# A change to a kernel

A Trainium2 kernel in raw Bass. Each change is traced through the code before it is run; then its result is given, and at the end why.

## The inputs

From the reference program:

~~~python
D_MODEL = 1024
BATCH = 1
SEQ = 1024
DEPTH = 1
DEC_BATCH = 8
DEC_SEQ = 16
PAST_LEN = 1024
CHUNK = 64
A_PAST_CHUNKS = 8
A_BAND = A_PAST_CHUNKS + 1
A_REACH = A_PAST_CHUNKS * CHUNK
N_HEADS_A = 8
HEAD_DIM_A = 64
WIDTH_A = N_HEADS_A * HEAD_DIM_A
REL_CLIP = 128
N_HEADS_B = 4
HEAD_DIM_B = 128
WIDTH_B = N_HEADS_B * HEAD_DIM_B
CONV_W = 4
B_CONV_DIM = 3 * WIDTH_B
N_HEADS_X = 4
HEAD_DIM_X = D_MODEL // N_HEADS_X
N_MEM = 256
D_FF = 2816
EPS = 1e-6
OFF_A = 0
OFF_B = OFF_A + 3 * WIDTH_A
OFF_Z = OFF_B + B_CONV_DIM
OFF_BETA = OFF_Z + WIDTH_B
OFF_DECAY = OFF_BETA + N_HEADS_B
OFF_GATE = OFF_DECAY + N_HEADS_B
N_IN = OFF_GATE + 2 * D_MODEL
kernel_name = 'hybrid_stream_band_attn_gated_delta_step'
~~~

The reference program's inputs, by name, type and shape:

~~~text
x_prompt: float32 [1, 1024, 1024]
x_sample: float32 [8, 16, 1024]
cache_a_k: float32 [1, 8, 512, 8, 64]
cache_a_v: float32 [1, 8, 512, 8, 64]
state_b_conv: float32 [1, 8, 3, 1536]
state_b_s: float32 [1, 8, 4, 128, 128]
cache_mem_k: float32 [1, 8, 256, 4, 256]
cache_mem_v: float32 [1, 8, 256, 4, 256]
mem_prompt: float32 [1, 256, 1024]
ffn1_norm: float32 [1, 1024]
ffn1_w_gate: float32 [1, 1024, 2816]
ffn1_w_up: float32 [1, 1024, 2816]
ffn1_w_down: float32 [1, 2816, 1024]
mix_norm: float32 [1, 1024]
w_in: float32 [1, 1024, 5640]
a_rel_bias: float32 [1, 8, 257]
b_conv_w: float32 [1, 4, 1536]
b_a_log: float32 [1, 4]
b_dt_bias: float32 [1, 4]
b_out_norm: float32 [1, 128]
w_branch_a: float32 [1, 512, 1024]
w_branch_b: float32 [1, 512, 1024]
w_mix_out: float32 [1, 1024, 1024]
xattn_norm: float32 [1, 1024]
mem_norm: float32 [1, 1024]
xattn_wq: float32 [1, 1024, 1024]
xattn_wk: float32 [1, 1024, 1024]
xattn_wv: float32 [1, 1024, 1024]
xattn_wo: float32 [1, 1024, 1024]
ffn2_norm: float32 [1, 1024]
ffn2_w_gate: float32 [1, 1024, 2816]
ffn2_w_up: float32 [1, 1024, 2816]
ffn2_w_down: float32 [1, 2816, 1024]
final_norm: float32 [1024]
~~~

## The kernel

This version passes the check below. Parts that the changes do not touch are left out, as marked.

~~~python
from contextlib import ExitStack
import numpy as np
import concourse.bass as bass
from concourse import mybir
F32 = mybir.dt.float32
F32R = mybir.dt.float32r
ALU = mybir.AluOpType
ACT = mybir.ActivationFunctionType
AX_X = mybir.AxisListType.X
P = 128
D = 1024
KD = D // P
SEQ = 1024
DB, DS = 8, 16
T = SEQ + DB * DS
# ... lines 16 to 19 left out
HA, DHA, REACH, REL = 8, 64, 512, 128
HB, DHB, CW = 4, 128, 4
HX, DHX, NMEM = 4, 256, 256
WIN = REACH + P
# ... lines 24 to 29 left out
RING = 3
# ... lines 31 to 33 left out
        self.sem = ctx.enter_context(nc.semaphore(name))
        self.base = 0
    def at(self, k):
        return self.base + k
# ... lines 38 to 42 left out
    same = sharing(j, turn)
    at = same.index(j)
# ... lines 45 to 72 left out
def split_units(pool, k, turns, jobs, norm=None):
    turn = len(jobs)
    def one(i, j):
        s, same = slot(j, turn), sharing(j, turn)
# ... lines 77 to 79 left out
        pool.wait_ge(k.raw_landed[s].sem, k.raw_landed[s].at(16 * len(same) * i + 16 * (same.index(j) + 1)))
# ... lines 81 to 107 left out
        for i, (wh, wl, xh, xl) in enumerate(tiles):
# ... lines 109 to 118 left out
class Filler:
    PIECES = 3 * KD
    def __init__(self, main, units, plan, ahead=0):
        self.main, self.units, self.plan, self.ahead = main, units, plan, ahead
        self.count = 3 * units
        assert sum(plan) == self.count * self.PIECES, sum(plan)
    def jobs(self):
        return tuple(3 * (u + 1) for u in range(self.main + self.units))
    def products(self, k, pe, i, place, xh, xl):
        turn, per_turn = self.main + self.units, 3 * (self.main + self.units)
        first = sum(self.plan[:place])
        for m in range(first, first + self.plan[place]):
            g, r = 3 * self.main + m // self.PIECES, m % self.PIECES
            u, n, part, c = g // 3, g % 3, r // KD, r % KD
            if r == 0:
                if n == 0:
                    pe.wait_ge(k.unit_split.sem, k.unit_split.at(turn * i + (turn * self.ahead + u + 1)))
                pe.wait_ge(k.evacuated.sem, k.evacuated.at(per_turn * i + (per_turn * self.ahead + g + 1)))
            w = (k.w_lo if part == 2 else k.w_hi)[slot(u, turn)]
            mm = pe.matmul(k.ps[g % 2][:, 0:THIRD], w[:, c * P:(c + 1) * P],
                           (xl if part == 1 else xh)[:, c, n * THIRD:(n + 1) * THIRD], start=(r == 0),
                           stop=(r == self.PIECES - 1))
            if r == self.PIECES - 1:
                mm.then_inc(k.dense_done.sem, 1)
    def finished(self, place, places=1):
        a = sum(self.plan[:place])
        b = sum(self.plan[:place + places])
        return [3 * self.main + g for g in range(self.count) if a < (g + 1) * self.PIECES <= b]
def ffn_phase(nc, k, name, norm, x, xh, xl, work, bias_rows=None):
# ... lines 148 to 153 left out
    with nc.Block() as block:
# ... lines 155 to 218 left out
        def _(dve):
# ... lines 220 to 223 left out
            with dve.Fori(0, turns) as i:
                for c in range(2):
                    for n in range(3):
# ... lines 227 to 232 left out
                        dve.tensor_tensor(hid[:, j % 2, :], up, gate[:, n, :], ALU.mult).then_inc(k.hid_made.sem, 1)
# ... lines 234 to 240 left out
                for n in range(3):
                    for d in range(KD):
                        dve.wait_ge(k.dense_done.sem, k.dense_done.at(JOBS * i + (g + 1)))
                        xs = x[:, d, n * THIRD:(n + 1) * THIRD]
                        dve.scalar_tensor_tensor(out=xs, in0=k.ps[g % NPS][:, 0:THIRD], scalar=0.5, in1=xs,
                                                 op0=ALU.mult, op1=ALU.add).then_inc(k.x_added.sem, 1)
# ... lines 247 to 261 left out
class Norm:
# ... lines 263 to 267 left out
        self.rinv = nc.alloc_sbuf_tensor_at(name + "_rinv", [P, 2, cols], F32,
                                            offset=work + 8 * KD * cols if rinv_at is None else rinv_at)
# ... lines 270 to 286 left out
    def root(self, act, n):
# ... lines 288 to 295 left out
        act.activation(r, r, ACT.Exp, scale=-0.5).then_inc(s.nrinv.sem, 1)
# ... lines 297 to 309 left out
    def upper(self, act, n):
        s = self.s
        for h in range(2):
            c = slice(4 * h, 4 * h + 4)
            act.wait_ge(s.nscaled.sem, s.nscaled.at(2 * n + h + 1))
            act.activation(self.hi[:, c, self.cols(n)], self.tmp[:, n % 2, c, :], ACT.Copy).then_inc(s.nhi.sem, 1)
# ... lines 316 to 333 left out
    def vector(self, dve, both=False):
# ... lines 335 to 372 left out
class Core:
    def __init__(self, nc, ctx):
        self.nc, self.ctx, self.tokens, self.next_unit = nc, ctx, [], 0
        self.turn_sizes, self.phase, self.ahead, self.split_ahead = (2 * KD, 6, 7, 4, KD, KD, 2, KD, 6), 0, 0, False
        at = (nc.sbuf_base + 63) // 64 * 64
        self.ones = nc.alloc_sbuf_tensor_at("ones", [P, P], F32, offset=at)
        self.ident = nc.alloc_sbuf_tensor_at("ident", [P, P], F32, offset=at + 512)
# ... lines 380 to 389 left out
        self.psum = ctx.enter_context(nc.psum_tensor("psum", [P, 8, 512], F32))
        self.ps = [self.psum[:, b, :] for b in range(8)]
# ... lines 392 to 400 left out
        self.loaded = self.counter("loaded")
        self.table_loaded, self.rows_made = self.counter("table_loaded"), self.counter("rows_made")
        self.rows_stored = self.counter("rows_stored")
        self.v_turned, self.vn_ready = self.counter("v_turned"), self.counter("vn_ready")
        self.qbd_zero, self.qbd_ready, self.masked = self.counter("qbd_zero"), self.counter("qbd_ready"), self.counter("masked")
        self.scored, self.biased, self.maxed = self.counter("scored"), self.counter("biased"), self.counter("maxed")
        self.exped, self.inverted, self.normed = self.counter("exped"), self.counter("inverted"), self.counter("normed")
# ... lines 408 to 413 stand in the diff
        self.merged, self.gated = self.counter("merged", 2), self.counter("gated")
        self.squared = self.counter("squared")
        self.lned = self.counter("lned")
        self.sq_summed = self.counter("sq_summed")
        self.rooted = self.counter("rooted")
# ... lines 419 to 474 left out
    def counter(self, name, tokens=0):
        s = Counter(self.nc, self.ctx, name)
        if tokens:
            self.tokens.append((s, tokens))
        return s
class BiasRows:
    def __init__(self, nc, k, work):
        self.k, self.far = k, NBIAS - (2 * REL + 1)
        self.rows = nc.alloc_sbuf_tensor_at("bias_rows", [P, HA, NBIAS], F32, offset=work)
# ... lines 484 to 486 left out
    def spread(self, dve):
        dve.wait_ge(self.k.table_loaded.sem, self.k.table_loaded.at(16))
        dve.tensor_copy(self.rows[:, :, 0:self.far], self.rows[:, :, self.far:self.far + 1]
                        .to_broadcast([P, HA, self.far])).then_inc(self.k.rows_made.sem, 1)
    def store(self, act):
        act.wait_ge(self.k.rows_made.sem, self.k.rows_made.at(1))
        act.dma_start(self.k.bias_dram[:, 0:HA * NBIAS], self.rows[:].rearrange("p h m -> p (h m)"))\
# ... lines 494 to 496 left out
def attention_phase(nc, k, make_norm, decay, xh, xl, x, x_to, work):
    at = [work]
    def sb(name, shape):
        t = nc.alloc_sbuf_tensor_at(name, shape, F32, offset=at[0])
# ... lines 501 to 507 stand in the diff
    bias, bias_s = sb("a_bias", [P, 2, WIN]), sb("a_bias_s", [P, REACH + DS])
    nmax, rsum, rinv = sb("a_nmax", [P, 2]), sb("a_rsum", [P, 2]), sb("a_rinv", [P, 2])
    decay.rows = q
    norm = make_norm(at[0])
# ... lines 512 to 528 stand in the diff
            decay.load(sp)
            def store_x():
                for c in range(KD):
                    sp.dma_start(x_to[c], x[:, c, :]).then_inc(k.loaded.sem, 16)
            load_units(sp, k, k.next_unit, PAIRS, 7, then=store_x)
        @block.gpsimd
        def _(pool):
# ... lines 536 to 597 stand in the diff
                for u in range(3):
                    pe.wait_ge(k.unit_split.sem, k.unit_split.at(7 * i + (u + 1)))
                    for n in range(3):
                        g = 3 * u + n
                        pe.wait_ge(k.evacuated.sem, k.evacuated.at(DONE * i + max(g + 1, 2)))
                        tiles = [(k.w_hi[u][:, c * P:(c + 1) * P], k.w_lo[u][:, c * P:(c + 1) * P],
                                  xh[:, c, :], xl[:, c, :]) for c in range(KD)]
                        product(pe, k.ps[g % ND][:, 0:THIRD], tiles, n * THIRD, (n + 1) * THIRD)\
                            .then_inc(k.dense_done.sem, 1)
                pe.wait_ge(k.evacuated.sem, k.evacuated.at(DONE * i + (9 + ND)))
                for t in range(8):
                    mm = pe.transpose(psT[:, t * P:(t + 1) * P], vt[:, t * P:(t + 1) * P], k.ident[:, :])
                mm.then_inc(k.v_turned.sem, 1)
                for b in range(DB):
# ... lines 612 to 630 stand in the diff
            def evacuate(i, g):
                act.wait_ge(k.dense_done.sem, k.dense_done.at(DONE * i + (g + 1)))
                u, n = g // 3 - 3, g % 3
                row, src = stash[:, u % 2, :], k.ps[g % ND]
                if n == 0:
                    act.wait_ge(k.kv_slot[u % 2].sem, k.kv_slot[u % 2].at(32 * i + (16 * (u // 2) + 32)))
                if u == 3:
                    act.activation(row[:, n * THIRD:(n + 1) * THIRD], src[:, 0:THIRD], ACT.Copy)\
                        .then_inc(k.evacuated.sem, 1)
                elif n < 2:
                    act.activation(row[:, CW - 1 + n * THIRD:CW - 1 + (n + 1) * THIRD], src[:, 0:THIRD], ACT.Copy)\
                        .then_inc(k.evacuated.sem, 1)
                else:
                    act.activation(row[:, CW - 1 + 2 * THIRD:PADP], src[:, 0:THIRD - P], ACT.Copy)
# ... lines 645 to 647 left out
                if n == 2:
                    act.wait_ge(k.evacuated.sem, k.evacuated.at(DONE * i + (g + 1 + ND)))
# ... lines 650 to 653 left out
            with act.Fori(0, PAIRS) as i:
                act.wait_ge(k.valued.sem, k.valued.at(STEPS * i + 1))
                loads = []
                for h in range(2):
                    loads.append((bias[:, h, :], shifted[2 * i + h][:, 0:WIN]))
                    for b in range(4):
                        r = 32 * b + 16 * h
                        loads.append((bias_s[r:r + 16, :], shifted[2 * i + h][0:16, 0:REACH + DS]))
                for dst, src in loads:
                    act.dma_start(dst, src).then_inc(k.a_loaded.sem, 16)
                for g in range(9):
                    if g == 3:
                        act.wait_ge(k.kv_stored.sem, k.kv_stored.at(32 * i + 32))
                    act.wait_ge(k.dense_done.sem, k.dense_done.at(DONE * i + (g + 1)))
                    dst = (q, kt, vt)[g // 3][:, (g % 3) * THIRD:(g % 3 + 1) * THIRD]
                    act.activation(dst, k.ps[g % ND][:, 0:THIRD], ACT.Copy,
                                   scale=DHA ** -0.5 if g < 3 else 1.0).then_inc(k.evacuated.sem, 1)
                    if g == 5:
# ... lines 672 to 730 stand in the diff
            act.wait_ge(k.ya_stored.sem, k.ya_stored.at(16 * PAIRS + 16))
            act.wait_ge(k.kv_stored.sem, k.kv_stored.at(32 * PAIRS + 32))
            for b in range(2):
                act.wait_ge(k.kv_slot[b].sem, k.kv_slot[b].at(32 * PAIRS + 32))
        @block.vector
        def _(dve):
            decay.split_weights(dve)
            norm.vector(dve)
# ... lines 739 to 746 stand in the diff
                for h in range(2):
# ... lines 748 to 789 stand in the diff
    decay.done()
# ... lines 791 to 798 stand in the diff
def delta_constants():
    j, i = np.arange(P)[:, None], np.arange(P)[None, :]
    same = j // DS == i // DS
    out = [j <= i, (j <= i) & same, np.where(j <= i, 0, NEG), np.where((j <= i) & same, 0, NEG), same]
    for level in range(7):
        half = 1 << level
        out.append((i // (2 * half) == j // (2 * half)) & (i % (2 * half) >= half) & (j % (2 * half) < half))
    streams = (j // DS) == np.arange(DB)[None, :]
# ... lines 807 to 810 left out
class Decay:
    def __init__(self, nc, k):
        NM = 12
        at = [SBUF_END - 4 * (NM * P + DB) - 3 * 4 * KD * 8 - 32 * 3 - 736 - 3 * 160]
        def sb(name, shape, dt=F32):
            t = nc.alloc_sbuf_tensor_at(name, shape, dt, offset=at[0])
            at[0] += (4 * int(np.prod(shape[1:])) + 31) // 32 * 32
            return t
# ... lines 819 to 828 left out
        self.per = sb("b_per", [P, HB, 5, NT_TILES])
        self.t1, self.t2, self.t3 = (sb(n, [P, HB, NT_TILES]) for n in ("b_t1", "b_t2", "b_t3"))
        self.banks, self.raw, self.sums = (k.ps[7], k.ps[2], k.ps[3]), k.ps[7][:, 400:], k.ps[3]
    def load(self, sp):
        k = self.k
        for dst, src in ((self.consts[:], k.b_consts), (self.w8[:], k.w_beta_decay),
                         (self.rate[:], k.a_log.partition_broadcast(P)), (self.dtb[:], k.dt_bias.partition_broadcast(P)),
                         (self.gn[:], k.b_gain)):
            sp.dma_start(dst, src).then_inc(k.b_loaded.sem, 16)
    def products(self, pe, norm, xh, xl):
        k = self.k
        pe.wait_ge(k.pre_split.sem, k.pre_split.at(2))
        for n in range(3):
            for h in range(2):
                pe.wait_ge(norm.s.nsplit[h].sem, norm.s.nsplit[h].at(n + 1))
            tiles = [(self.w8h[:, c, :], self.w8l[:, c, :], xh[:, c, :], xl[:, c, :]) for c in range(KD)]
            product(pe, self.banks[n][0:8, 0:THIRD], tiles, n * THIRD, (n + 1) * THIRD).then_inc(k.pre_third.sem, 1)
        pe.wait_ge(k.pre_copied.sem, k.pre_copied.at(3))
        for t in range(NT_TILES):
            mm = pe.transpose(self.raw[:, 8 * t:8 * t + 8], self.rows[0:8, t * P:(t + 1) * P], k.ident[0:8, 0:8])
        mm.then_inc(k.pre_pe.sem, 1)
# ... lines 850 to 852 left out
        for dst, m16, m in ((0, self.upto16, self.upto), (64, self.same16, k.ones[:, :])):
# ... lines 854 to 856 left out
    def scalar_before(self, act):
        k, t2, t3 = self.k, self.t2, self.t3
        act.wait_ge(k.b_loaded.sem, k.b_loaded.at(80))
        act.activation(self.rate[:, :], self.rate[:, :], ACT.Exp).then_inc(k.pre_act.sem, 1)
        act.wait_ge(k.pre.sem, k.pre.at(1))
        act.activation(t2[:], t2[:], ACT.Exp).then_inc(k.pre_act.sem, 1)
        act.wait_ge(k.pre.sem, k.pre.at(4))
        act.activation(t3[:], t3[:], ACT.Exp).then_inc(k.pre_act.sem, 1)
        act.wait_ge(k.pre_act.sem, k.pre_act.at(3))
        act.activation(t3[:], t3[:], ACT.Ln, bias=1.0).then_inc(k.pre_act.sem, 1)
    def scalar_behind(self, act):
        k, t2, t3 = self.k, self.t2, self.t3
        act.wait_ge(k.pre.sem, k.pre.at(10))
        act.activation(t2[:], t2[:], ACT.Exp).then_inc(k.pre_act.sem, 1)
        act.wait_ge(k.pre_act.sem, k.pre_act.at(5))
        act.wait_ge(k.pre.sem, k.pre.at(12))
        act.activation(self.per[:, :, 2, :], t3[:], ACT.Exp).then_inc(k.pre_act.sem, 1)
# ... lines 874 to 887 left out
    def vector_before(self, dve):
# ... lines 889 to 891 left out
        dve.tensor_scalar(t2[:], self.both(0), -1.0, None, ALU.mult).then_inc(k.pre.sem, 1)
# ... lines 893 to 895 left out
        dve.tensor_scalar(t3[:], t1[:], -1.0, None, ALU.mult).then_inc(k.pre.sem, 1)
# ... lines 897 to 899 left out
        dve.tensor_scalar(t2[:], t2[:], 1.0, None, ALU.add).then_inc(k.pre.sem, 1)
        dve.wait_ge(k.pre.sem, k.pre.at(5))
        dve.reciprocal(self.per[:, :, 0, :], t2[:]).then_inc(k.pre.sem, 1)
# ... lines 903 to 906 left out
        dve.scalar_tensor_tensor(out=t1[:], in0=t1[:], scalar=-1.0, in1=self.rate[:, :].unsqueeze(2).to_broadcast(wide),
                                 op0=ALU.mult, op1=ALU.mult).then_inc(k.pre.sem, 1)
    def vector_behind(self, dve):
        k, t1, t2, t3, per = self.k, self.t1, self.t2, self.t3, self.per
# ... lines 911 to 916 left out
        dve.tensor_scalar(per[:, :, 3, 8:9], gc1, -1.0, None, ALU.mult).then_inc(k.pre.sem, 1)
        dve.wait_ge(k.pre.sem, k.pre.at(11))
        dve.tensor_tensor(t3[:, :, 0:8], gl8, per[:, :, 3, 0:8], ALU.add)
        dve.tensor_tensor(t3[:, :, 8:9], gl1, per[:, :, 3, 8:9], ALU.add).then_inc(k.pre.sem, 1)
# ... lines 921 to 932 left out
def delta_phase(nc, k, decay, xh, xl, work):
    at = [work]
    def sb(name, shape, dt=F32):
        t = nc.alloc_sbuf_tensor_at(name, shape, dt, offset=at[0])
        at[0] += (4 * int(np.prod(shape[1:])) + 31) // 32 * 32
        return t
# ... lines 939 to 941 left out
    level_mask, streams, gn, per = decay.level_mask, decay.streams, decay.gn, decay.per
# ... lines 943 to 958 left out
    S = sb("b_S", [P, 2, P])
# ... lines 960 to 969 left out
    ND = 2
# ... lines 971 to 976 left out
    filler = Filler(0, 4, plan)
# ... lines 978 to 985 left out
    with nc.Block() as block:
        @block.sync
        def _(sp):
            def projections(i):
                if not isinstance(i, int):
                    sp.wait_ge(k.wu_done.sem, k.wu_done.at(3 * i))
                for dst, src in ((cst[:], k.conv_state[i]), (cw[:], k.conv_w[i])):
                    sp.dma_start(dst, src).then_inc(k.conv_loaded.sem, 16)
# ... lines 994 to 1128 left out
        def _(act):
            def evacuate(i, place):
                evacuate_these(i, filler.finished(place))
            def evacuate_these(i, products):
                for g in products:
# ... lines 1134 to 1136 left out
                    act.activation(stash[:, b, :], k.ps[g % ND][:, 0:THIRD], ACT.Copy).then_inc(k.evacuated.sem, 1)
                    act.wait_ge(k.evacuated.sem, k.evacuated.at(12 * i + (g + 1 + ND)))
                    act.dma_start(k.gate_dram[4 * i + g // 3][:, third(g % 3)], stash[:, b, :])\
                        .then_inc(k.kv_slot[b].sem, 16)
            with act.Fori(0, HB) as i:
# ... lines 1142 to 1159 left out
                def square(r, src):
                    if r >= 2:
                        act.wait_ge(k.sq_summed.sem, k.sq_summed.at(9 * i + (r - 1)))
                    act.activation(sq[:, r % 2, :], src, ACT.Square).then_inc(k.squared.sem, 1)
                def root(r, scale):
# ... lines 1165 to 1173 left out
                    act.activation(rr[:, r % 2, :], rr[:, r % 2, :], ACT.Exp, scale=-0.5).then_inc(k.rooted.sem, 1)
# ... lines 1175 to 1182 left out
                for g in range(3):
                    act.wait_ge(k.rows_spread.sem, k.rows_spread.at(3 * i + (g + 1)))
                    act.activation(eg[:, third(g)], k.ps[2][:, 0:THIRD], ACT.Exp).then_inc(k.eg_ready.sem, 1)
                    act.wait_ge(k.dt_args.sem, k.dt_args.at(3 * i + (g + 1)))
                    act.activation(DT[:, third(g)], DT[:, third(g)], ACT.Exp).then_inc(k.dt_ready.sem, 1)
# ... lines 1188 to 1191 left out
                for g in range(3):
                    act.wait_ge(k.y_turned.sem, k.y_turned.at(3 * i + (g + 1)))
                    act.activation(X[:, third(g)], k.ps[2 + g][:, 0:THIRD], ACT.Copy).then_inc(k.x_started.sem, 1)
                for r in range(LV):
# ... lines 1196 to 1198 left out
                    act.activation(P1[:, third(r % 3)], bank(2, r)[:, 0:THIRD], ACT.Copy).then_inc(k.p1_ready.sem, 1)
# ... lines 1200 to 1202 left out
                for g in range(3):
                    act.wait_ge(k.wu_done.sem, k.wu_done.at(3 * i + (g + 1)))
                    act.activation(wT[:, third(g)], k.ps[2][:, 0:THIRD], ACT.Copy).then_inc(k.w_ready.sem, 1)
# ... lines 1206 to 1234 left out
        def _(dve):
            dve.memset(wz, 0.0)
            def convolution(i, ahead):
# ... lines 1238 to 1247 left out
                def tap(c, j):
                    pp, ss = pad[:, c, 0:PADP], pad[:, c, PADP:].rearrange("p (b c) -> p b c", c=PADS)
                    out = before_silu[c]
                    yp, ys = out[:, 0:SEQ], out[:, SEQ:T].rearrange("p (b c) -> p b c", c=DS)
# ... lines 1252 to 1501 left out
    for c, src in sources:
# ... lines 1503 to 1521 left out
def merge_phase(nc, k, sources, yh, yl, hi, lo, work, stage):
# ... lines 1523 to 1526 left out
    st = [nc.alloc_sbuf_tensor_at(f"e_st{b}", [P, KD, THIRD], F32, offset=at + RING * 4 * T) for b, at in enumerate(stage)]
# ... lines 1528 to 1605 left out
def residual_phase(nc, k, x, xh, xl, sources=None, work=None, x_from=None):
    order = job_order(KD)
    if sources:
        st = [nc.alloc_sbuf_tensor_at(f"r_st{b}", [P, KD, THIRD], F32, offset=work + 4 * KD * THIRD * b) for b in range(2)]
# ... lines 1610 to 1663 left out
def cross_phase(nc, k, make_norm, xh, xl, room1, room2):
    at = {1: room1, 2: room2}
    def sb(name, room, shape):
        t = nc.alloc_sbuf_tensor_at(name, shape, F32, offset=at[room])
        at[room] += (4 * int(np.prod(shape[1:])) + 31) // 32 * 32
        return t
# ... lines 1670 to 1674 left out
    sc, pt = sb("x_sc", 1, [P, 2, NMEM]), sb("x_pt", 1, [P, 2, 2, P])
    oc = sb("x_o", 2, [P, 2, 2, P])
    nmax, rsum, rinv = (sb(n, 2, [P, 2]) for n in ("x_nmax", "x_rsum", "x_rinv"))
    STEPS = 9
    filler = Filler(0, 2, [32] + [8] * 8 + [0, 8] + [4] * 8 + [8], ahead=1)
# ... lines 1680 to 1682 left out
    with nc.Block() as block:
# ... lines 1684 to 1690 left out
        def _(pe):
            def scores(i, s):
                pe.wait_ge(k.score_read.sem, k.score_read.at(STEPS * i + (s + 1)))
                o = bank(2, s)
                if s < 8:
                    for c in range(2):
                        mm = pe.matmul(o[:, 0:NMEM], q[:, c, s * P:(s + 1) * P], mk[:, c, :], start=(c == 0),
                                       stop=(c == 1))
                else:
                    for b in range(DB):
                        r = 32 * (b // 2)
                        for c in range(2):
                            mm = pe.matmul(o[r:r + 32, 0:NMEM], qz[:, c, b, :], sk[:, c, b, :],
                                           start=(b % 2 == 0 and c == 0), stop=(b % 2 == 1 and c == 1),
                                           tile_position=(0, r))
                mm.then_inc(k.scored.sem, 1)
            def turn_probs(i, s):
                pe.wait_ge(k.normed.sem, k.normed.at(STEPS * i + (s + 1)))
                if s >= 2:
                    pe.wait_ge(k.pt_ready.sem, k.pt_ready.at(STEPS * i + (s - 1)))
                for j in range(2):
                    mm = pe.transpose(bank(4, s)[:, j * P:(j + 1) * P], sc[:, s % 2, j * P:(j + 1) * P], k.ident[:, :])
                mm.then_inc(k.turned.sem, 1)
            def values(i, s, fill):
# ... lines 1715 to 1770 left out
        def _(act):
            def evacuate(i, g, ahead):
                act.wait_ge(k.dense_done.sem, k.dense_done.at(6 * i + (6 * ahead + g + 1)))
                act.activation(qn[:, g // 3, g % 3 * THIRD:(g % 3 + 1) * THIRD], k.ps[g % 2][:, 0:THIRD], ACT.Copy,
                               scale=DHX ** -0.5).then_inc(k.evacuated.sem, 1)
# ... lines 1776 to 1780 left out
            def turn(i, fill):
# ... lines 1782 to 1792 left out
                def exps(s):
                    act.wait_ge(k.maxed.sem, k.maxed.at(STEPS * i + (s + 1)))
                    if s >= 2:
                        act.wait_ge(k.turned.sem, k.turned.at(STEPS * i + (s - 1)))
                    b = s % 2
                    act.activation(sc[:, b, :], bank(2, s)[:, 0:NMEM], ACT.Exp, bias=nmax[:, b:b + 1],
                                   accum_out=rsum[:, b:b + 1]).then_inc(k.score_read.sem, 1)
                def copy_turned(s):
                    act.wait_ge(k.turned.sem, k.turned.at(STEPS * i + (s + 1)))
                    if s >= 2:
                        act.wait_ge(k.valued.sem, k.valued.at(STEPS * i + (s - 1 + 1)))
                    act.activation(pt[:, s % 2].rearrange("p j c -> p (j c)"), bank(4, s)[:, 0:NMEM], ACT.Copy)\
                        .then_inc(k.pt_ready.sem, 1)
                def copy_o(s):
                    b = s % 2
                    act.wait_ge(k.valued.sem, k.valued.at(STEPS * i + (s + 1 + 1)))
                    act.wait_ge(k.kv_slot[b].sem, k.kv_slot[b].at(16 * (5 - b) * i + (16 * (s // 2) + 32)))
                    act.activation(oc[:, b], bank(6, s)[:, 0:2 * P].rearrange("p (c t) -> p c t", c=2), ACT.Copy)\
                        .then_inc(k.o_read.sem, 1)
                    act.wait_ge(k.o_read.sem, k.o_read.at(STEPS * i + (s + 1)))
                    act.dma_start(k.o_dram[bass.ds(2 * i, 2), :, s * P:(s + 1) * P].rearrange("c p t -> p c t"), oc[:, b])\
                        .then_inc(k.kv_slot[b].sem, 16)
# ... lines 1815 to 1834 left out
        def _(dve):
# ... lines 1836 to 1838 left out
            with dve.Fori(0, HX) as i:
# ... lines 1840 to 1850 left out
                def logits(s):
                    dve.wait_ge(k.scored.sem, k.scored.at(STEPS * i + (s + 1)))
                    if s >= 2:
                        dve.wait_ge(k.score_read.sem, k.score_read.at(STEPS * i + (s - 1 + 2)))
                    dve.tensor_reduce(nmax[:, s % 2:s % 2 + 1], bank(2, s)[:, 0:NMEM], AX_X, ALU.max, negate=True)\
                        .then_inc(k.maxed.sem, 1)
                def normalise(s):
                    b = s % 2
                    dve.wait_ge(k.score_read.sem, k.score_read.at(STEPS * i + (s + 1 + 2)))
                    dve.reciprocal(rinv[:, b:b + 1], rsum[:, b:b + 1]).then_inc(k.inverted.sem, 1)
                    dve.wait_ge(k.inverted.sem, k.inverted.at(STEPS * i + (s + 1)))
                    dve.tensor_scalar(sc[:, b, :], sc[:, b, :], rinv[:, b:b + 1], None, ALU.mult)\
                        .then_inc(k.normed.sem, 1)
# ... lines 1864 to 1971 left out
def kernel(**inputs):
# ... lines 1973 to 2013 left out
    yp, ys = frames(r["y_out"])
# ... lines 2015 to 2024 left out
~~~

## The check

Each version is built for the chip and then run in the instruction-level simulator with its race detector on. The run must end, and the outputs must be finite and agree with the reference within bounds. A version can fail by a data race, a semaphore race, a deadlock, NaN or inf, wrong values, a read of memory that it has not written, or a refusal by the build. The simulator fills memory that was never written with NaN and refuses most reads of bytes that still belong to an earlier tile.

## Change 1, to the kernel above

~~~diff
--- before.py
+++ after.py
@@ -408,6 +408,8 @@
         self.turned, self.pt_ready = self.counter("turned"), self.counter("pt_ready")
         self.valued, self.o_read = self.counter("valued", 1), self.counter("o_read")
         self.a_loaded, self.kv_stored = self.counter("a_loaded"), self.counter("kv_stored", 32)
+        self.cache_loaded, self.vns_clear = self.counter("cache_loaded"), self.counter("vns_clear")
+        self.ys_turned = self.counter("ys_turned")
         self.ya_stored = self.counter("ya_stored", 16)
         self.kv_slot = [self.counter(f"slot_stored{b}", 32) for b in range(2)]
         self.score_read = self.counter("score_read", 2)
@@ -501,7 +503,7 @@
         at[0] += (4 * int(np.prod(shape[1:])) + 31) // 32 * 32
         return t
     kc, vc = sb("a_kc", [P, DB, REACH]), sb("a_vc", [P, DB, 4, P])
-    vns = sb("a_vns", [DS, DB, P])
+    vns = sb("a_vns", [P, DB, P])
     at[0] = work + 4 * KD * T
     q, kt, vt = sb("a_q", [P, T]), sb("a_k", [P, T]), sb("a_v", [P, T])
     qbd = sb("a_qbd", [P, DB, 32])
@@ -512,17 +514,22 @@
     vn = sb("a_vn", [P, 8, P])
     sc, pt = sb("a_sc", [P, 2, WIN]), sb("a_pt", [P, 2, 5, P])
     ya = sb("a_y", [P, T])
-    PAIRS, STEPS, ND = HA // 2, 18, 2
+    PAIRS, ND = HA // 2, 2
     stash = sb("a_stash", [P, 2, PADDED])
-    filler = Filler(3, 4, [14] * 16 + [8] * 2 + [5] * 8 + [8])
+    ys = bias_s[:, 0:2 * P]
+    TILES = (0, 1, 2, 3, None, 4, 5, 6, 7)
+    STEPS, SAMPLE = len(TILES), TILES.index(None)
+    filler = Filler(3, 4, [14, 8, 18, 8, 20, 8, 22, 8] + [26, 8] * 5 + [12])
     DONE = 9 + filler.count
-    psS, psT = k.psum[:, 3:5, :].rearrange("p b c -> p (b c)"), k.psum[:, 5:7, :].rearrange("p b c -> p (b c)")
-    obank = (7, 2)
+    flat = k.psum.rearrange("p b c -> p (b c)")
+    psS, psT, psO = flat[:, 2 * 512:5 * 512], flat[:, 5 * 512:7 * 512], k.ps[7]
     shifted = k.bias_dram_flat[P - 1:P - 1 + P * (k.bias_pitch - 1)].rearrange("(q m) -> q m", q=P)[:, 0:HA * NBIAS]\
         .rearrange("q (h m) -> h q m", h=HA)
     def window(t):
         n = min(5, t + 1)
         return t + 1 - n, n
+    def keys_of(s):
+        return 4 if TILES[s] is None else window(TILES[s])[1]
     with nc.Block() as block:
         @block.sync
         def _(sp):
@@ -536,62 +543,82 @@
             split_units(pool, k, PAIRS, filler.jobs(), norm)
         @block.tensor
         def _(pe):
+            def tile_scores(s, h, col, a, b):
+                t = TILES[s]
+                k0 = window(t)[0]
+                hp = slice(64 * h, 64 * h + 64)
+                return pe.matmul(psS[:, col:col + (b - a) * P], q[hp, t * P:(t + 1) * P],
+                                 kt[hp, (k0 + a) * P:(k0 + b) * P], start=True, stop=True)
+            def stream_scores(g):
+                for b in range(4):
+                    st = 4 * g + b
+                    rows = slice(32 * b, 32 * b + 32)
+                    pe.matmul(psS[rows, 1024 * g:1024 * g + REACH], qbd[:, st, :], kc[:, st, :], start=True, stop=True,
+                              tile_position=(0, 32 * b))
+                for b in range(4):
+                    st = 4 * g + b
+                    rows = slice(32 * b, 32 * b + 32)
+                    new = 512 if g == 0 else 1024 - DS
+                    mm = pe.matmul(psS[rows, new:new + DS], qbd[:, st, :],
+                                   kt[:, SEQ + DS * st:SEQ + DS * (st + 1)], start=True, stop=True,
+                                   tile_position=(0, 32 * b))
+                return mm
             def scores(i, s):
                 if s >= 1:
-                    pe.wait_ge(k.biased.sem, k.biased.at(STEPS * i + s))
-                if s < 16:
-                    t, h = s // 2, s % 2
-                    k0, n = window(t)
-                    hp = slice(64 * h, 64 * h + 64)
-                    for a, b in ((0, min(4, n)), (4, n)):
-                        if b > a:
-                            mm = pe.matmul(psS[:, a * P:b * P], q[hp, t * P:(t + 1) * P],
-                                           kt[hp, (k0 + a) * P:(k0 + b) * P], start=True, stop=True)
-                    mm.then_inc(k.scored.sem, 1)
+                    pe.wait_ge(k.biased.sem, k.biased.at(2 * STEPS * i + 2 * s))
+                if s == SAMPLE:
+                    pe.wait_ge(k.cache_loaded.sem, k.cache_loaded.at(32 * i + 32))
+                    pe.wait_ge(k.qbd_ready.sem, k.qbd_ready.at(2 * i + 2))
+                    stream_scores(0)
+                    stream_scores(1).then_inc(k.scored.sem, 1)
                     return
-                for b in range(4):
-                    st = 4 * (s - 16) + b
-                    pe.matmul(psS[32 * b:32 * b + 32, 0:REACH], qbd[:, st, :], kc[:, st, :], start=True, stop=True,
-                              tile_position=(0, 32 * b))
-                    mm = pe.matmul(psS[32 * b:32 * b + 32, REACH:REACH + DS], qbd[:, st, :],
-                                   kt[:, SEQ + DS * st:SEQ + DS * (st + 1)], start=True, stop=True,
-                                   tile_position=(0, 32 * b))
-                mm.then_inc(k.scored.sem, 1)
-            def turn_probs(i, s):
-                pe.wait_ge(k.normed.sem, k.normed.at(STEPS * i + (s + 1)))
-                if s >= 1:
-                    pe.wait_ge(k.pt_ready.sem, k.pt_ready.at(STEPS * i + s))
-                b = s % 2
-                n = window(s // 2)[1] if s < 16 else 4
-                for j in range(n):
-                    mm = pe.transpose(psT[:, j * P:(j + 1) * P], sc[:, b, j * P:(j + 1) * P], k.ident[:, :])
-                if s >= 16:
-                    mm = pe.transpose(psT[0:DS, 4 * P:5 * P], sc[:, b, REACH:REACH + DS], k.ident[:, :])
+                n = keys_of(s)
+                tile_scores(s, 0, 0, 0, min(4, n))
+                if n < 5:
+                    tile_scores(s, 1, 1024, 0, n).then_inc(k.scored.sem, 1)
+                    return
+                tile_scores(s, 1, 1024, 1, 5)
+                tile_scores(s, 0, 512, 4, 5)
+            def last_scores(s):
+                if s != SAMPLE and keys_of(s) == 5:
+                    tile_scores(s, 1, 896, 0, 1).then_inc(k.scored.sem, 1)
+            def turn_probs(i, s, h):
+                pe.wait_ge(k.normed.sem, k.normed.at(2 * STEPS * i + 2 * s + h + 1))
+                if s + h >= 1:
+                    pe.wait_ge(k.pt_ready.sem, k.pt_ready.at(2 * STEPS * i + 2 * s + h))
+                for j in range(keys_of(s)):
+                    mm = pe.transpose(psT[:, j * P:(j + 1) * P], sc[:, h, j * P:(j + 1) * P], k.ident[:, :])
+                if s == SAMPLE:
+                    mm = pe.transpose(psT[0:DS, 4 * P:5 * P], sc[:, h, REACH:REACH + DS], k.ident[:, :])
                 mm.then_inc(k.turned.sem, 1)
             def values(i, s):
-                pe.wait_ge(k.pt_ready.sem, k.pt_ready.at(STEPS * i + (s + 1)))
-                o = k.ps[obank[(s // 2) % 2 if s < 16 else s % 2]]
-                b = s % 2
-                if s < 16:
-                    t, h = s // 2, s % 2
-                    k0, n = window(t)
-                    if h == 0 and t >= 2:
-                        pe.wait_ge(k.o_read.sem, k.o_read.at(10 * i + (t - 1)))
-                    for j in range(n):
-                        mm = pe.matmul(o[64 * h:64 * h + 64, 0:P], vn[:, k0 + j, 64 * h:64 * h + 64], pt[:, b, j, :],
-                                       start=(j == 0), stop=(j == n - 1), tile_position=(0, 64 * h))
+                pe.wait_ge(k.pt_ready.sem, k.pt_ready.at(2 * STEPS * i + 2 * s + 2))
+                if s == SAMPLE:
+                    for g in range(2):
+                        for j in range(5):
+                            for c in range(4):
+                                st = 4 * g + c
+                                mm = pe.matmul(psT[32 * c:32 * c + 32, g * P:(g + 1) * P],
+                                               pt[:, g, j, 32 * c:32 * c + 32],
+                                               vc[:, st, j, :] if j < 4 else vns[:, st, :],
+                                               start=(j == 0), stop=(j == 4), tile_position=(0, 32 * c))
                     mm.then_inc(k.valued.sem, 1)
                     return
-                pe.wait_ge(k.o_read.sem, k.o_read.at(10 * i + (8 + (s - 16) - 1)))
-                for c in range(4):
-                    st = 4 * (s - 16) + c
-                    out = o[:, 32 * c:32 * c + 32]
-                    for j in range(4):
-                        pe.matmul(out, vc[:, st, j, :], pt[:, b, j, 32 * c:32 * c + 32], start=(j == 0), stop=False)
-                    mm = pe.matmul(out, vns[0:DS, st, :], pt[0:DS, b, 4, 32 * c:32 * c + 32], start=False, stop=True)
-                    if c == 3:
-                        mm.then_inc(k.valued.sem, 1)
-                    filler.products(k, pe, i, 18 + 4 * (s - 16) + c, xh, xl)
+                t = TILES[s]
+                k0, n = window(t)
+                if t >= 1:
+                    pe.wait_ge(k.o_read.sem, k.o_read.at(10 * i + (t if t < 4 else t + 2)))
+                o = psO[:, 0:P]
+                for j in range(n):
+                    for h in range(2):
+                        mm = pe.matmul(o[64 * h:64 * h + 64, :], vn[:, k0 + j, 64 * h:64 * h + 64], pt[:, h, j, :],
+                                       start=(j == 0), stop=(j == n - 1), tile_position=(0, 64 * h))
+                mm.then_inc(k.valued.sem, 1)
+            def turn_streams(i):
+                pe.wait_ge(k.o_read.sem, k.o_read.at(10 * i + 5))
+                for g in range(2):
+                    mm = pe.transpose(psO[:, g * P:(g + 1) * P], ys[:, g * P:(g + 1) * P], k.ident[:, :])
+                mm.then_inc(k.ys_turned.sem, 1)
             norm.tensor(pe)
             decay.products(pe, norm, xh, xl)
             with pe.Fori(0, PAIRS) as i:
@@ -612,19 +639,19 @@
                     mm = pe.transpose(psS[0:DS, b * P:(b + 1) * P], vt[:, SEQ + DS * b:SEQ + DS * (b + 1)], k.ident[:, :])
                 mm.then_inc(k.v_turned.sem, 1)
                 pe.wait_ge(k.vn_ready.sem, k.vn_ready.at(2 * i + 2))
-                for s in range(STEPS + 2):
-                    if s == 16:
-                        pe.wait_ge(k.a_loaded.sem, k.a_loaded.at(192 * i + 192))
-                        pe.wait_ge(k.qbd_ready.sem, k.qbd_ready.at(2 * i + 2))
-                    if s < STEPS:
-                        scores(i, s)
-                    if s >= 2:
-                        values(i, s - 2)
-                    if s < STEPS:
-                        filler.products(k, pe, i, s, xh, xl)
-                    if 1 <= s <= STEPS:
-                        turn_probs(i, s - 1)
-                filler.products(k, pe, i, 26, xh, xl)
+                for s in range(STEPS):
+                    scores(i, s)
+                    if s >= 1:
+                        values(i, s - 1)
+                    last_scores(s)
+                    filler.products(k, pe, i, 2 * s, xh, xl)
+                    if s == SAMPLE + 1:
+                        turn_streams(i)
+                    turn_probs(i, s, 0)
+                    filler.products(k, pe, i, 2 * s + 1, xh, xl)
+                    turn_probs(i, s, 1)
+                filler.products(k, pe, i, 2 * STEPS, xh, xl)
+                values(i, STEPS - 1)
             decay.block_sums(pe)
         @block.scalar
         def _(act):
@@ -672,59 +699,67 @@
                         act.wait_ge(norm.s.nscaled.sem, norm.s.nscaled.at(2 * norm.nb))
                         act.wait_ge(k.loaded.sem, k.loaded.at(16 * KD))
                         for dst, src in ((kc[:], k.k_cache[i]), (vc[:], k.v_cache[i])):
-                            act.dma_start(dst, src).then_inc(k.a_loaded.sem, 16)
+                            act.dma_start(dst, src).then_inc(k.cache_loaded.sem, 16)
                 act.wait_ge(k.evacuated.sem, k.evacuated.at(DONE * i + (9 + ND)))
                 act.dma_start(k.a_k_out[i], kt[:, :]).then_inc(k.kv_stored.sem, 16)
                 act.dma_start(k.a_v_out[i], vt[:, :]).then_inc(k.kv_stored.sem, 16)
                 act.wait_ge(k.v_turned.sem, k.v_turned.at(2 * i + 1))
-                act.activation(vn[:].rearrange("p t c -> p (t c)"), psT[:, :], ACT.Copy).then_inc(k.vn_ready.sem, 1)
+                act.activation(vn[:].rearrange("p t c -> p (t c)"), psT[:, 0:8 * P], ACT.Copy).then_inc(k.vn_ready.sem, 1)
                 act.wait_ge(k.v_turned.sem, k.v_turned.at(2 * i + 2))
-                act.activation(vns[:].rearrange("p t c -> p (t c)"), psS[0:DS, :], ACT.Copy).then_inc(k.vn_ready.sem, 1)
-                def exps(s):
-                    act.wait_ge(k.maxed.sem, k.maxed.at(STEPS * i + (s + 1)))
-                    n = window(s // 2)[1] * P if s < 16 else REACH + DS
-                    b = s % 2
-                    act.activation(sc[:, b, 0:n], sc[:, b, 0:n], ACT.Exp, bias=nmax[:, b:b + 1],
-                                   accum_out=rsum[:, b:b + 1]).then_inc(k.exped.sem, 1)
-                def copy_turned(s):
-                    act.wait_ge(k.turned.sem, k.turned.at(STEPS * i + (s + 1)))
-                    if s >= 2:
-                        act.wait_ge(k.valued.sem, k.valued.at(STEPS * i + (s - 1 + 1)))
-                    n = window(s // 2)[1] if s < 16 else 4
-                    b = s % 2
-                    if s >= 16:
-                        act.activation(pt[0:DS, b, 4, :], psT[0:DS, 4 * P:5 * P], ACT.Copy)
-                    act.activation(pt[:, b, 0:n, :].rearrange("p t c -> p (t c)"), psT[:, 0:n * P], ACT.Copy)\
+                act.wait_ge(k.vns_clear.sem, k.vns_clear.at(1))
+                act.activation(vns[0:DS].rearrange("p t c -> p (t c)"), psS[0:DS, 0:8 * P], ACT.Copy)\
+                    .then_inc(k.vn_ready.sem, 1)
+                def exps(s, h):
+                    act.wait_ge(k.maxed.sem, k.maxed.at(2 * STEPS * i + 2 * s + h + 1))
+                    n = keys_of(s) * P if s != SAMPLE else REACH + DS
+                    act.activation(sc[:, h, 0:n], sc[:, h, 0:n], ACT.Exp, bias=nmax[:, h:h + 1],
+                                   accum_out=rsum[:, h:h + 1]).then_inc(k.exped.sem, 1)
+                def copy_turned(s, h):
+                    act.wait_ge(k.turned.sem, k.turned.at(2 * STEPS * i + 2 * s + h + 1))
+                    if s >= 1:
+                        act.wait_ge(k.valued.sem, k.valued.at(STEPS * i + (s + 1)))
+                    n = keys_of(s)
+                    if s == SAMPLE:
+                        act.activation(pt[0:DS, h, 4, :], psT[0:DS, 4 * P:5 * P], ACT.Copy)
+                    act.activation(pt[:, h, 0:n, :].rearrange("p t c -> p (t c)"), psT[:, 0:n * P], ACT.Copy)\
                         .then_inc(k.pt_ready.sem, 1)
                 def copy_o(s):
                     act.wait_ge(k.valued.sem, k.valued.at(STEPS * i + (s + 1 + 1)))
-                    if s == 1:
+                    if s == 0:
                         act.wait_ge(k.ya_stored.sem, k.ya_stored.at(16 * i + 16))
-                    if s < 16:
-                        t = s // 2
-                        act.activation(ya[:, t * P:(t + 1) * P], k.ps[obank[t % 2]][:, 0:P], ACT.Copy)\
-                            .then_inc(k.o_read.sem, 1)
+                    if s == SAMPLE:
+                        act.wait_ge(k.biased.sem, k.biased.at(2 * STEPS * i + 2 * SAMPLE + 2))
+                        act.activation(ys, psT[:, 0:2 * P], ACT.Copy).then_inc(k.o_read.sem, 1)
                         return
-                    o = k.ps[obank[s % 2]]
-                    for h in range(2):
-                        hp = slice(64 * h, 64 * h + 64)
-                        c0 = SEQ + 64 * (s - 16)
-                        a = act.activation(ya[hp, c0:c0 + 64].rearrange("p (b c) -> p b c", c=16),
-                                           o[hp, 0:P].rearrange("p (b c) -> p b c", c=32)[:, :, 16 * h:16 * h + 16],
-                                           ACT.Copy)
+                    t = TILES[s]
+                    act.activation(ya[:, t * P:(t + 1) * P], psO[:, 0:P], ACT.Copy)\
+                        .then_inc(k.o_read.sem, 1)
+                def copy_streams():
+                    act.wait_ge(k.ys_turned.sem, k.ys_turned.at(i + 1))
+                    for g in range(2):
+                        for h in range(2):
+                            hp = slice(64 * h, 64 * h + 64)
+                            c0 = SEQ + 64 * g
+                            a = act.activation(ya[hp, c0:c0 + 64].rearrange("p (b c) -> p b c", c=16),
+                                               psO[hp, g * P:(g + 1) * P].rearrange("p (b c) -> p b c", c=32)
+                                               [:, :, 16 * h:16 * h + 16], ACT.Copy)
                     a.then_inc(k.o_read.sem, 1)
-                for s in range(STEPS + 3):
+                for s in range(STEPS):
                     if s >= 1:
-                        for g in filler.finished(s - 1) if s <= STEPS else filler.finished(18 + 4 * (s - 19), 4):
-                            evacuate(i, g)
-                    if s < STEPS:
-                        exps(s)
-                    if 1 <= s <= STEPS:
-                        copy_turned(s - 1)
-                    if s >= 3 and ((s - 3) % 2 == 1 or s - 3 >= 16):
-                        copy_o(s - 3)
-                for g in filler.finished(26):
+                        copy_o(s - 1)
+                    exps(s, 0)
+                    exps(s, 1)
+                    for g in filler.finished(2 * s):
+                        evacuate(i, g)
+                    if s == SAMPLE + 1:
+                        copy_streams()
+                    copy_turned(s, 0)
+                    for g in filler.finished(2 * s + 1):
+                        evacuate(i, g)
+                    copy_turned(s, 1)
+                for g in filler.finished(2 * STEPS):
                     evacuate(i, g)
+                copy_o(STEPS - 1)
                 act.wait_ge(k.o_read.sem, k.o_read.at(10 * i + 10))
                 act.dma_start(k.ya_dram[i], ya[:, :]).then_inc(k.ya_stored.sem, 16)
             decay.scalar_behind(act)
@@ -739,8 +774,11 @@
             decay.copy_rows(dve)
             decay.vector_before(dve)
             dve.wait_ge(norm.s.nsplit[1].sem, norm.s.nsplit[1].at(norm.nb))
+            dve.memset(pt[:, :, 4, :], 0.0)
             dve.memset(stash[:], 0.0).then_inc(k.stash_clear.sem, 1)
             dve.memset(qbd[:], 0.0).then_inc(k.qbd_zero.sem, 1)
+            dve.wait_ge(k.loaded.sem, k.loaded.at(16 * KD))
+            dve.memset(vns[:], 0.0).then_inc(k.vns_clear.sem, 1)
             dve.wait_ge(k.qbd_zero.sem, k.qbd_zero.at(1))
             with dve.Fori(0, PAIRS) as i:
                 dve.wait_ge(k.evacuated.sem, k.evacuated.at(DONE * i + (3 + ND)))
@@ -748,42 +786,45 @@
                     hp = slice(64 * h, 64 * h + 64)
                     dve.tensor_copy(qbd[hp, :, 16 * h:16 * h + 16], q[hp, SEQ:T].rearrange("p (b c) -> p b c", c=DS))\
                         .then_inc(k.qbd_ready.sem, 1)
-                dve.wait_ge(k.a_loaded.sem, k.a_loaded.at(192 * i + 192))
+                dve.wait_ge(k.a_loaded.sem, k.a_loaded.at(160 * i + 160))
                 for h in range(2):
                     dve.memset(bias[0:64, h, WIN - 64:WIN], NEG)
                     m = dve.memset(bias[64:P, h, 0:64], NEG)
                 m.then_inc(k.masked.sem, 1)
                 dve.wait_ge(k.masked.sem, k.masked.at(i + 1))
-                def logits(s):
-                    dve.wait_ge(k.scored.sem, k.scored.at(STEPS * i + (s + 1)))
-                    if s >= 2:
-                        dve.wait_ge(k.turned.sem, k.turned.at(STEPS * i + (s - 1)))
-                    b = s % 2
-                    if s < 16:
-                        n = window(s // 2)[1] * P
-                        add = bias[:, s % 2, WIN - n:WIN]
+                def logits(s, h):
+                    dve.wait_ge(k.scored.sem, k.scored.at(STEPS * i + s + 1))
+                    if s >= 1:
+                        dve.wait_ge(k.turned.sem, k.turned.at(2 * STEPS * i + 2 * (s - 1) + h + 1))
+                    if s != SAMPLE:
+                        n = keys_of(s) * P
+                        col = (1024 if n < WIN else 896) if h else 0
+                        add = dve.tensor_tensor(sc[:, h, 0:n], psS[:, col:col + n], bias[:, h, WIN - n:WIN], ALU.add)
                     else:
-                        n, add = REACH + DS, bias_s[:, :]
-                    dve.tensor_tensor(sc[:, b, 0:n], psS[:, 0:n], add, ALU.add).then_inc(k.biased.sem, 1)
-                    dve.wait_ge(k.biased.sem, k.biased.at(STEPS * i + (s + 1)))
-                    dve.tensor_reduce(nmax[:, b:b + 1], sc[:, b, 0:n], AX_X, ALU.max, negate=True)\
+                        n = REACH + DS
+                        new = 512 if h == 0 else 1024 - DS
+                        dve.tensor_tensor(sc[:, h, 0:REACH], psS[:, 1024 * h:1024 * h + REACH], bias_s[:, 0:REACH], ALU.add)
+                        add = dve.tensor_tensor(sc[:, h, REACH:n], psS[:, new:new + DS], bias_s[:, REACH:n], ALU.add)
+                    add.then_inc(k.biased.sem, 1)
+                    dve.wait_ge(k.biased.sem, k.biased.at(2 * STEPS * i + 2 * s + h + 1))
+                    dve.tensor_reduce(nmax[:, h:h + 1], sc[:, h, 0:n], AX_X, ALU.max, negate=True)\
                         .then_inc(k.maxed.sem, 1)
-                def normalise(s):
-                    b = s % 2
-                    n = window(s // 2)[1] * P if s < 16 else REACH + DS
-                    dve.wait_ge(k.exped.sem, k.exped.at(STEPS * i + (s + 1)))
-                    dve.reciprocal(rinv[:, b:b + 1], rsum[:, b:b + 1]).then_inc(k.inverted.sem, 1)
-                    dve.wait_ge(k.inverted.sem, k.inverted.at(STEPS * i + (s + 1)))
-                    dve.tensor_scalar(sc[:, b, 0:n], sc[:, b, 0:n], rinv[:, b:b + 1], None, ALU.mult)\
+                def normalise(s, h):
+                    n = keys_of(s) * P if s != SAMPLE else REACH + DS
+                    dve.wait_ge(k.exped.sem, k.exped.at(2 * STEPS * i + 2 * s + h + 1))
+                    dve.reciprocal(rinv[:, h:h + 1], rsum[:, h:h + 1]).then_inc(k.inverted.sem, 1)
+                    dve.wait_ge(k.inverted.sem, k.inverted.at(2 * STEPS * i + 2 * s + h + 1))
+                    dve.tensor_scalar(sc[:, h, 0:n], sc[:, h, 0:n], rinv[:, h:h + 1], None, ALU.mult)\
                         .then_inc(k.normed.sem, 1)
-                for s in range(STEPS + 1):
-                    if s < STEPS:
-                        logits(s)
-                    if s >= 1:
-                        normalise(s - 1)
+                for s in range(STEPS):
+                    logits(s, 0)
+                    logits(s, 1)
+                    normalise(s, 0)
+                    normalise(s, 1)
             decay.vector_behind(dve)
     units_done(k, PAIRS, 7)
     k.qbd_zero.base += 1
+    k.vns_clear.base += 1
     k.stash_clear.base += 1
     k.loaded.base += 16 * KD
     norm.done()
@@ -791,8 +832,9 @@
     for b in range(2):
         k.kv_slot[b].base += 32 * PAIRS
     for s_, n in ((k.dense_done, DONE), (k.evacuated, DONE), (k.v_turned, 2), (k.vn_ready, 2), (k.scored, STEPS),
-                  (k.biased, STEPS), (k.maxed, STEPS), (k.exped, STEPS), (k.inverted, STEPS), (k.normed, STEPS),
-                  (k.turned, STEPS), (k.pt_ready, STEPS), (k.valued, STEPS), (k.o_read, 10), (k.a_loaded, 192),
+                  (k.biased, 2 * STEPS), (k.maxed, 2 * STEPS), (k.exped, 2 * STEPS), (k.inverted, 2 * STEPS),
+                  (k.normed, 2 * STEPS), (k.turned, 2 * STEPS), (k.pt_ready, 2 * STEPS), (k.valued, STEPS),
+                  (k.o_read, 10), (k.a_loaded, 160), (k.cache_loaded, 32), (k.ys_turned, 1),
                   (k.kv_stored, 32), (k.ya_stored, 16), (k.masked, 1), (k.qbd_ready, 2)):
         s_.base += n * PAIRS
 MASKS = ("upto", "upto16", "future", "future16", "same16")
~~~

### Trace

1. The hunks in order.
 - Core: three new counters, `cache_loaded`, `vns_clear`, `ys_turned`.
 - Buffers: `vns` grows from 16 to 128 partitions.
 - Layout: `STEPS` becomes 9 with `TILES`, `SAMPLE` = 4; `ys` aliases `bias_s[:, 0:256]`; new filler plan; `psS` is banks 2-4, `psT` banks 5-6, `psO` bank 7; dense products stay in banks 0-1.
 - PE: both heads of a tile per step; streams form one step; stream values go to `psT`, then `turn_streams` into `psO`.
 - ACT: caches count on `cache_loaded`; exps, copies and evacuations are reordered.
 - DVE: clears of `pt[:, :, 4, :]` and `vns`; `logits` and `normalise` per (s, h).
 - Tail: bases.

2. Plan. 14+8+18+8+20+8+22+8 = 106, 5*34 = 170, plus 12 gives 288 = 12*24, which the assert needs. There are 8+10+1 = 19 places, and the last index used is 2*9 = 18.

3. SBUF. `kc` 16384 + `vc` 16384 + `vns` 8*128*4 = 4096 give 36864 bytes per partition. The reset is at `work + 4 * KD * T` = 36864. The fit is exact, and `vns` takes the same bytes per partition as before.

4. Score columns. For n<5, h0 uses 0:n*128 (bank 2) and h1 uses 1024 onward (bank 4). For n=5, h0 has 0:512 and 512:640; h1 has 1024:1536 for chunks 1-4 and 896:1024 for chunk 0. DVE reads 0:640 and 896:1536, in key order. Each matmul stays in one bank.

5. Do row tiles collide in bank 3? h0 chunk 4 runs on rows 0-63 and h1 chunk 0 on rows 64-127, both into bank 3. The Trainium skill's PSUM page forbids different row tiles in one bank at the same time. `last_scores(s)` comes after `values(i, s - 1)`, whose matmuls contract over all 128 rows. n=5 needs t>=4, so s>=5, and those values always exist. In-order matmuls with a full-array one between separate the two.

6. Stream scores. Group 0 writes bank 2 and 512:528; group 1 writes bank 4 and 1008:1024. Each matmul is its own group with `start=True`, so cleared bits lose nothing. `logits` reads `new` = 512 or 1008, matching.

7. Reuse of `psS`. `scores(s)` waits `biased` at 18i+2s, which is both logits of s-1. For s=0 the reader is ACT's `vns` copy, covered by `vn_ready` 2i+2. The next trip's V transposes follow PE's `normed` waits for s=8. At i=0 bank 2 was a decay bank; `pre_copied.at(3)` precedes.

8. Reuse of `psT`. `turn_probs(s,h)` waits `pt_ready` 18i+2s+h, all earlier copies. `values(SAMPLE)` waits 18i+10, so both stream copies are done before bank 5 is overwritten. Its reader is `copy_o(4)`; PE's `turn_streams` waits `o_read` 10i+5 before `turn_probs(5,0)`. That closes it.

9. `o_read` counts: s=0..3 give 4, `ys` copy 5, `copy_streams` 6, tiles 4..7 give 10. Values waits: t=1,2,3 wait for 1,2,3; t=4 waits 6; t=7 waits 9. `turn_streams` at 5 follows tile 3's copy. Does t=0 of the next trip lack a wait? It waits on the trip's `pt_ready`, issued by ACT after `copy_o(8)` and its `o_read` 10i+10 wait. It is ordered.

10. Accumulation. Tile values alternate h within j: h0 owns quadrants 0-1, h1 quadrants 2-3, and zero regions are per quadrant, so the interleaved groups do not disturb each other. Stream values interleave c over four quadrants; g=1 starts after g=0 has stopped, and only bits are cleared, so g=0's data stays.

11. Stream values at j=4 now contract over 128 rows. `pt` rows 16:128 of slot 4 are zero from the memset in trip 0, and in later trips finite leftovers of tile 7. `vns` rows 16:128 are zero and never rewritten. The product is 0, with no NaN.

12. Does the `pt` memset hit norm's scratch? It may overlap `tmp`, and the nearby wait names only `nsplit[1]`. However `decay.products` waits both `nsplit[0]` and `nsplit[1]` through n=2 and then transposes the rows. DVE's `copy_rows` must supply `pre_copied` from those products. The body of `copy_rows` is left out, but it reads their PSUM results, so the scratch is finished.

13. The `vns` memset lies on `x`. DVE waits `loaded.at(16 * KD)` for the stores of `x`; norm readers finished as in step 12. ACT's write waits `vns_clear.at(1)`; base += 1 once matches. Could this new wait hang? ACT waits for the same stores at g==5 before any logits exist, and `stash_clear` and `qbd_zero` are issued before it.

14. `ys` over `bias_s`. ACT waits `biased` 18i+10, after both stream logits. The reload in the next trip waits `valued` 9(i+1)+1; with one token that is all nine values, and `turn_streams` precedes the later ones on PE. No logits after s=4 read `bias_s`.

15. The stream result: `ys` row 32c+16h+tok, column 64h+d. After the transpose, `psO` partition 64h+d, column 32c+16h+tok; `copy_streams` takes `[:, :, 16h:16h+16]` into `ya[hp, ...]`. The layout is right.

16. `pt` and `sc` are now indexed by h. `copy_turned(s,h)` waits `valued` 9i+s+1, meaning s values are done, so s-1 is read. `logits(s,h)` waits `turned` 18i+2(s-1)+h+1. `nmax` is rewritten only after `normalise(s-1,h)` waited `exped`; `rsum` is rewritten after `maxed(s,h)`, later on DVE than the reciprocal.

17. Run s=5 for a cycle. PE: scores(5), values(4), last_scores, filler 10, turn_streams, turn_probs(5,0). ACT: copy_o(4), exps(5,0..1), evacuate, copy_streams, copy_turned(5,0). DVE: logits(5), normalise(5). Each wait is on something earlier. A 26-piece place may start group g+2 needing g evacuated; ACT reaches that after exps(s,1), whose `scored` precedes the place. At s=8 PE does filler 18 and then values(8), and ACT evacuates, then `copy_o(8)`. No cycle.

18. DMA counts: 2*(1+4) = 10 bias loads, 160; caches 32 on their own counter, awaited at full value by PE before `kc` and `vc` are read. Tail bases match: 2*STEPS, STEPS, 10, 160, 32, 1.

19. `flat = k.psum.rearrange(...)` acts on the tensor itself, where the earlier line sliced first. No printed line shows this method on the handle; it is a small remaining risk. The total number of semaphores is not visible either.

20. Nothing found fails. The riskiest new access is stream values in `psT` bank 5, followed by probability transposes; `pe.wait_ge(k.o_read.sem, k.o_read.at(10 * i + 5))` closes it. The forecast is that the version passes.

Verdict before the run: it passes the check (chance of passing: 84 in 100).

### Result

The version failed with a data race.

~~~text
PsumBankConflict: PSUM bank conflict (core 0): PE WRITE(psum) and the earlier PE WRITE(psum) both use PSUM bank 3, partitions 0-31, and nothing orders them: the earlier instruction is PE instruction #5754 and engine PE is only synchronized with PE instructions through #5751. PSUM collision: two Tensor Engine matmuls from different row tiles (stationary operands at SBUF partitions 0 and 64, tiling mode 64x128) write the same PSUM bank quadrant (partitions 0-127 and 0-127) without ordering. The PE array runs different row tiles of one tiling mode concurrently; on trn2 this is NRT error 1004 (PSUM_COLLISION) at 4 or more fp32 columns per matmul and silently wrong sums at 1-2 columns.
Prior Instruction I-3022 :  PE Matmult out=[dt.float32@psum_set+1536:[[4096, 128], [1, 128]]] in=[dt.float32@a_k_2050_set+512:[[1152, 64], [1, 128]], dt.float32@a_q_2049_set+512:[[1152, 64], [1, 128]]] start_tensor_calc=True stop_tensor_calc=True tile_size=(64, 128) tile_position=(0, 0) 
Current Instruction I-3066 :  PE Matmult out=[dt.float32@psum_set+1920:[[4096, 128], [1, 128]]] in=[dt.float32@a_k_2050_set+73728:[[1152, 64], [1, 128]], dt.float32@a_q_2049_set+74240:[[1152, 64], [1, 128]]] start_tensor_calc=True stop_tensor_calc=True tile_size=(64, 128) tile_position=(64, 0)  update:S[scored]++1
~~~

## Trying a fix

The prior matmul writes psum column 1536, bank 3, with row tile 0: `tile_scores(s, 0, 512, 4, 5)`. The current one writes column 1920 of bank 3 with row tile 64: `tile_scores(s, 1, 896, 0, 1)`. The `a_q` offset 512 gives t=4, so s=5. The change issues both heads of this tile into bank 3 in one step. Before, a `biased` wait stood between heads. Now only `values(i, s - 1)` lies between, and its `pt_ready` wait likely covers PE only through #5751, before #5754. Interposed 128-row matmuls supply no completion wait, contrary to step 5. A repair can let the row 0 write finish before `last_scores` writes. Its own counter does so for s=5 to 8 and leaves `scored` alone. Other step pairs use separate banks or wait `biased`.

~~~diff
--- before.py
+++ after.py
@@ -411,4 +411,5 @@
         self.cache_loaded, self.vns_clear = self.counter("cache_loaded"), self.counter("vns_clear")
         self.ys_turned = self.counter("ys_turned")
+        self.row_scored = self.counter("row_scored")
         self.ya_stored = self.counter("ya_stored", 16)
         self.kv_slot = [self.counter(f"slot_stored{b}", 32) for b in range(2)]
@@ -579,7 +580,8 @@
                     return
                 tile_scores(s, 1, 1024, 1, 5)
-                tile_scores(s, 0, 512, 4, 5)
+                tile_scores(s, 0, 512, 4, 5).then_inc(k.row_scored.sem, 1)
             def last_scores(s):
                 if s != SAMPLE and keys_of(s) == 5:
+                    pe.wait_ge(k.row_scored.sem, k.row_scored.at(4 * i + s - SAMPLE))
                     tile_scores(s, 1, 896, 0, 1).then_inc(k.scored.sem, 1)
             def turn_probs(i, s, h):
@@ -835,5 +837,5 @@
                   (k.biased, 2 * STEPS), (k.maxed, 2 * STEPS), (k.exped, 2 * STEPS), (k.inverted, 2 * STEPS),
                   (k.normed, 2 * STEPS), (k.turned, 2 * STEPS), (k.pt_ready, 2 * STEPS), (k.valued, STEPS),
-                  (k.o_read, 10), (k.a_loaded, 160), (k.cache_loaded, 32), (k.ys_turned, 1),
+                  (k.o_read, 10), (k.a_loaded, 160), (k.cache_loaded, 32), (k.ys_turned, 1), (k.row_scored, 4),
                   (k.kv_stored, 32), (k.ya_stored, 16), (k.masked, 1), (k.qbd_ready, 2)):
         s_.base += n * PAIRS
~~~

The increment rides on the row 0 matmul itself, and `last_scores` waits for it before row tile 64 enters bank 3. Steps 5 to 8 count 1 to 4 in each trip, and the base rises by 4 per pair. The increment precedes its wait on PE, so no cycle arises. The patch takes one more semaphore, whose total is not printed; a later fault could still have been hidden by the first. Chance of passing: 84 in 100.

The patched version passed the check.

The run confirms that the completion wait between the two row tiles ends the report, and no second fault shows; nothing was run on a chip. The patch cures the ordering without undoing part of the change. It gives up only the freedom to start `last_scores` before the row 0 product completes, and costs one semaphore. Its counts, 1 to 4 and base 4 per pair, hold. The printed lines show no other place to mend.

## Why change 1 failed

The deciding rule, in the message and on the Trainium skill's PSUM page: different row tiles may not write one bank at the same time, and software must synchronize them.

Harm on a chip is unclear and not run: the collision is a real hardware error, but 40 matmuls contracting over 128 rows stand between this pair.

The trace in hindsight. The forecast was wrong. Step 5 found the exact pair, bank and rule, then closed it with "In-order matmuls with a full-array one between separate the two." That takes issue order for completion. Nor is any of the matmuls between full-array: those of `values` span all 128 rows, but with `tile_position=(0, 32 * c)` or `(0, 64 * h)` each takes only 32 or 64 columns. The Trainium skill's TensorE page gives in-order start and completion, yet also has tiles overlapping about 4 ns apart, and its PSUM page leaves the synchronization to software. The patched version keeps the same matmuls in the same order and adds only the completion wait.

The removed lines were a further sign. The heads alternated by step there, with a wait before each; the change puts both heads behind one such wait. Step 20 then named the stream values as the riskiest access instead of this pair. The counts in steps 2 and 9, 288 pieces and ten `o_read` increments, hold.

To carry over. When a change issues matmuls from different row tiles of one tiling mode, list each PSUM bank and quadrant that both write, and require before the second an explicit drain or a PE wait that can pass only once the first has completed. It may wait on the first matmul itself, as here, or on its reader, as the `biased` wait did. Intervening matmuls, full-array ones included, do not count as that order for the checker.
